# A change to a kernel

A Trainium2 kernel in raw Bass. Each change is traced through the code before it is run; then its result is given, and at the end why.

## The inputs

From the reference program:

~~~python
D_MODEL = 1024
BATCH = 1
SEQ = 512
DEPTH = 2
CHUNK = 64
Q_BLOCK = 128
A_WIDTH = D_MODEL // 2
A_HEADS = 4
A_DK = A_WIDTH // A_HEADS
A_DV = A_WIDTH // A_HEADS
B_WIDTH = D_MODEL - A_WIDTH
B_HEADS = 4
B_HEAD_DIM = B_WIDTH // (2 * B_HEADS)
EVEN_IN = 4 * A_WIDTH + 3 * B_WIDTH
C_HEADS = 16
C_HEAD_DIM = D_MODEL // C_HEADS
ODD_IN = 4 * D_MODEL + C_HEADS
D_FF = -(-8 * D_MODEL // (3 * 256)) * 256
N_EVEN = (DEPTH + 1) // 2
N_ODD = DEPTH // 2
ALPHA = (2 * DEPTH) ** 0.25
BETA = (8 * DEPTH) ** -0.25
MASK_VALUE = -1e30
kernel_name = "hybrid_hgrn2_diffattn_fox_deepnorm"
F32 = jnp.float32
_drawn_inputs = setup_inputs
def setup_inputs(seed: int = 0) -> dict:
    key = jax.random.key(seed)
    ks = jax.random.split(key, 21)
    nrm = lambda k, shape, s: jax.random.normal(k, shape, F32) * s
    d_in = D_MODEL ** -0.5
    return {
        "x": nrm(ks[0], (BATCH, SEQ, D_MODEL), 1.0),
        "even_w_in": nrm(ks[1], (N_EVEN, D_MODEL, EVEN_IN), d_in),
        "even_w_out": nrm(ks[2], (N_EVEN, D_MODEL, D_MODEL), d_in * BETA),
        "hgrn_lb_logits": nrm(ks[3], (N_EVEN, A_WIDTH), 0.1),
        "diff_lq1": nrm(ks[4], (N_EVEN, B_HEAD_DIM), 0.1),
        "diff_lk1": nrm(ks[5], (N_EVEN, B_HEAD_DIM), 0.1),
        "diff_lq2": nrm(ks[6], (N_EVEN, B_HEAD_DIM), 0.1),
        "diff_lk2": nrm(ks[7], (N_EVEN, B_HEAD_DIM), 0.1),
        "hgrn_norm_g": 1.0 + nrm(ks[8], (N_EVEN, A_DV), 0.02),
        "diff_norm_g": 1.0 + nrm(ks[9], (N_EVEN, 2 * B_HEAD_DIM), 0.02),
        "fox_w_in": nrm(ks[10], (N_ODD, D_MODEL, ODD_IN), d_in),
        "fox_w_out": nrm(ks[11], (N_ODD, D_MODEL, D_MODEL), d_in * BETA),
        "fox_b_f": 2.0 + nrm(ks[12], (N_ODD, C_HEADS), 0.1),
        "fox_qnorm_g": 1.0 + nrm(ks[13], (N_ODD, C_HEAD_DIM), 0.02),
        "fox_knorm_g": 1.0 + nrm(ks[14], (N_ODD, C_HEAD_DIM), 0.02),
        "ffn_w1": nrm(ks[15], (DEPTH, D_MODEL, 2 * D_FF), d_in),
        "ffn_w2": nrm(ks[16], (DEPTH, D_FF, D_MODEL), D_FF ** -0.5 * BETA),
        "ln1_g": 1.0 + nrm(ks[17], (DEPTH, D_MODEL), 0.02),
        "ln1_b": nrm(ks[18], (DEPTH, D_MODEL), 0.02),
        "ln2_g": 1.0 + nrm(ks[19], (DEPTH, D_MODEL), 0.02),
        "ln2_b": nrm(ks[20], (DEPTH, D_MODEL), 0.02),
    }
def setup_inputs(seed=0):
    import zlib
    import numpy as np
    out = dict(_drawn_inputs(seed))
    spreads = {}
    factors = {'diff_lq1': 3.054,
     'diff_lk1': 8.0,
     'diff_lq2': 8.0,
     'diff_lk2': 3.491,
     'hgrn_norm_g': 8.0,
     'diff_norm_g': 8.0,
     'fox_b_f': 64.0,
     'fox_qnorm_g': 8.0,
     'fox_knorm_g': 8.0}
    for name, (base, spread) in spreads.items():
        noise = np.random.default_rng([zlib.crc32(name.encode()), seed]).standard_normal(out[name].shape)
        drawn = base * np.exp(spread * noise) if base else spread * noise
        out[name] = __import__('jax').numpy.asarray(drawn.astype(out[name].dtype))
    for name, factor in factors.items():
        out[name] = (out[name] * factor).astype(out[name].dtype)
    return out
~~~

## The kernel

This version passes the check below. Parts that the changes do not touch are left out, as marked.

~~~python
import math
from contextlib import ExitStack
import concourse.bass as bass
from concourse import mybir
F32 = mybir.dt.float32
F32R = mybir.dt.float32r
BF16 = mybir.dt.bfloat16
U16 = mybir.dt.uint16
ALU = mybir.AluOpType
ACT = mybir.ActivationFunctionType
AX_X = mybir.AxisListType.X
P = 128
D = 1024
TS = 512
NT = TS // P
KD = D // P
DEPTH = 2
AH = 4
FH = 16
HD = 64
# ... lines 21 to 35 left out
PAIRS = FH // 2
# ... lines 37 to 39 left out
def weight_chunks(w):
# ... lines 41 to 46 left out
    def heads_major(stage, m, i, k0):
        rows = m[k0 * P:(k0 + KD // 2) * P, :].rearrange("(k p) n -> p k n", p=P)
# ... lines 49 to 97 left out
def build(nc, w, out):
# ... lines 99 to 102 left out
    with ExitStack() as ctx:
# ... lines 104 to 123 left out
        ident_bf = place("ident_bf", [P], BF16, 2)
        fox_mask = place("fox_mask", [P], BF16, 2)
        diff_mask = place("diff_mask", [P], BF16, 2)
        level_mask = place("level_mask", [len(LEVELS), P], BF16, 2)
        small = place("small", [48], F32, 4)
        eps_ln = place("eps_ln", [8], F32, 4)
        pick = place("pick", [FH], BF16, 2)
# ... lines 131 to 166 left out
        qk, e = take("qk", [2, 2, 2, TS], F32, 0)
# ... lines 168 to 173 left out
        p_fox, e = take("p_fox", [3, 2, TS], F32, e)
# ... lines 175 to 181 left out
        c_rows = at("c_rows", [P, TS], BF16, arena + 4 * e)
# ... lines 183 to 186 left out
        banks = ctx.enter_context(nc.psum_tensor("banks", [P, 8, 512], F32))
        psum = [banks[:, b, :] for b in range(8)]
        def sem(name):
            return ctx.enter_context(nc.semaphore(name))
# ... lines 191 to 202 left out
        S = {}
# ... lines 204 to 206 left out
        named("zeros", "norm_done", "o_ready", "up_lo", "fox_lo", "first_in", "first_hi", "first_lo", "oe_normed", "oe_z", "oe_hi", "oe_lo", "od_hi", "od_lo", "var_ready", "root_ready", "silu_done", "h_hi", "h_lo", "h_mul",
# ... lines 208 to 211 left out
              "fmax", "fexp", "fnorm", "fpT_a", "fpT_b", "c_split", "c_in", "o_gated", "o_hi", "o_lo")
        chunk_used = {}
        PAIR = {(t, t): t for t in range(NT)} | {(0, 1): 4, (2, 3): 5, (0, 2): 6, (0, 3): 7, (1, 2): 8, (1, 3): 9}
        uses, bank_count, last = {}, [0] * 8, [None] * 8
# ... lines 216 to 218 left out
        consts = [(masks_f32, w["c_masks"]),
# ... lines 220 to 225 left out
                  (gains[0:FH, 6:7], w["fox_b_f"].rearrange("o d -> d o")),
                  (gains[0:FH, 2:4], w["c_ones"][0:FH, :]),
# ... lines 228 to 230 left out
        lam_loads = [(lam_rows[:, i * HD:(i + 1) * HD], w[n][0:1, :].to_broadcast([P, HD]))
                     for i, n in enumerate(("diff_lq1", "diff_lk1", "diff_lq2", "diff_lk2"))]
# ... lines 233 to 253 left out
        for i, (c, p) in enumerate(mixed):
# ... lines 255 to 286 left out
                else:
                    out += [(c, p) for c in cs for p in range(PIECES)]
            return out
        F_UNITS = PAIRS * NT
        fox_steps = [(piece, None) for piece in pieces_of(FOX_LEAD)]
        for j, part in enumerate(FOX_PARTS):
            share = [[2, 1] * 4, [2, 1] * 4, [2] * 4 + [1] * 4, [2] * 6 + [0] * 2][j]
            between = pieces_of(part)
            for i, n in enumerate(share):
                mine, between = between[:n], between[n:]
# ... lines 297 to 303 stand in the diff
            c, p = fox_steps[i][0]
            stage = chunks[c][0]
            if stage[3] != "h" or c != stage_chunks[stage][1]:
                return None
            j = int(stage[4])
            return j, p, j * NT + p
        def values_at(i):
            if not 0 <= i < len(fox_steps) or fox_steps[i][0] is None:
                return None
# ... lines 313 to 315 left out
        def gate_at(i):
            if not 0 <= i < len(fox_steps) or fox_steps[i][0] is None:
# ... lines 318 to 323 left out
        def first_step(stage, n=0):
            return [i for i, (piece, _) in enumerate(fox_steps) if piece and piece[0] == stage_chunks[stage][n]][0]
# ... lines 326 to 357 left out
        for at, (c, p) in enumerate(mixed):
# ... lines 359 to 388 left out
        def h_buf(j):
            return psum[4 + j % 2]
        @block.tensor
        def _(pe):
            mm = nc.tensor.matmul
            def open_bank(key, bank, reader):
                if last[bank]:
                    who, count = last[bank]
                    pe.wait_ge(freed[who][bank], count)
                read_count[reader][bank] += 1
                bank_count[bank] += 1
                last[bank] = (reader, read_count[reader][bank])
                uses[key] = (bank, bank_count[bank], reader)
                return psum[bank]
            def close_bank(key, ins):
                ins.then_inc(bank_full[uses[key][0]], 1)
            def used_with_bank(c, key):
                chunk_used[c] = (bank_full[uses[key][0]], uses[key][1])
# ... lines 407 to 416 left out
            def products(acc, l_hi, l_lo, r_hi, r_lo, first, final):
                mm(acc, l_hi, r_lo, start=first, stop=False)
                mm(acc, l_lo, r_hi, start=False, stop=False)
                return mm(acc, l_hi, r_hi, start=False, stop=final)
# ... lines 421 to 423 left out
            def feature_chunk(c, reader):
                stage, _, _ = chunks[c]
                weights_in(c)
                for j, key in enumerate(groups_of(c)):
                    acc = open_bank(key, next_gemm_bank(), reader)
# ... lines 429 to 434 left out
                    close_bank(key, ins)
# ... lines 436 to 438 left out
            def token_chunk(c, reader, src_hi, src_lo, k_base, first, final, width=512, places=None):
# ... lines 440 to 445 left out
                for t in range(NT):
                    key = (stage, t) if not isinstance(final, tuple) else (*final, t)
                    if first:
                        open_bank((stage, "acc", t, c), places[t] if places else next_gemm_bank(), reader)
                        acc_bank[t] = uses[(stage, "acc", t, c)]
                    acc = psum[acc_bank[t][0]][:, 0:width]
                    for k in range(nk):
# ... lines 453 to 455 left out
                        ins = products(acc, src_hi[:, k_base + k, tok], src_lo[:, k_base + k, tok],
                                       hi(c, k * width, width), lo(c, k * width, width),
                                       first and k == 0, bool(final) and k == nk - 1)
                    if final:
                        uses[key] = acc_bank[t]
                        close_bank(key, ins)
# ... lines 462 to 540 left out
            def even_out():
# ... lines 542 to 544 left out
                accs = (6, 7, 3, 0)
# ... lines 546 to 557 left out
                def first(t):
# ... lines 559 to 616 left out
            def fox_out():
# ... lines 618 to 620 left out
                def first(t):
# ... lines 622 to 758 left out
            def opening_chunk(c):
# ... lines 760 to 785 left out
                for j, key in enumerate(keys):
# ... lines 787 to 791 left out
                    close_bank(key, quarter(j, 1, 4))
# ... lines 793 to 796 left out
            def unit_products(u):
                kind, h, n = units[u]
                if kind in MM:
                    acc = open_bank(("unit", u), 4 + nth((*MM, "value"), u) % 4, "dve")
                    pe.wait_ge(S["decayed"], nth(MM, u) + 1)
                k, q = kT[:, h, :], qT[:, h, :]
                if kind == "diag":
                    for t in range(NT):
                        tok = slice(t * P, (t + 1) * P)
                        ins = mm(acc[:, tok], k[:, tok], q[:, tok], start=True, stop=True)
                if kind == "level":
                    z = 2 ** n
                    for t in range(NT):
                        tok = slice(t * P, (t + 1) * P)
                        ins = mm(halves(acc[:, tok], z)[:, :, 1, :], k[:, tok], halves(q[:, tok], z)[:, :, 1, :],
                                 start=True, stop=True)
                if kind == "near":
                    for i, t in enumerate((0, 2)):
                        ins = mm(acc[:, i * P:(i + 1) * P], k[:, t * P:(t + 1) * P], q[:, (t + 1) * P:(t + 2) * P],
                                 start=True, stop=True)
                if kind == "far":
                    for t in range(2):
                        ins = mm(acc[:, 2 * t * P:2 * (t + 1) * P], k[:, t * P:(t + 1) * P], q[:, 2 * P:4 * P],
                                 start=True, stop=True)
                if kind in MM:
                    close_bank(("unit", u), ins)
                if kind == "value":
                    acc = open_bank(("value", h), 4 + nth((*MM, "value"), u) % 4, "act")
                    pe.wait_ge(S["merge_done"], nth(MM, unit_of("far", h)) + 1)
                    pe.wait_ge(S["i_done"], NT)
                    for t in range(NT):
                        for s in range(t + 1):
                            ins = mm(acc[:, t * P:(t + 1) * P], scT[:, h % 2, PAIR[(s, t)], :],
                                     iv[:, s, h * P:(h + 1) * P], start=s == 0, stop=s == t)
                    close_bank(("value", h), ins)
# ... lines 832 to 849 left out
            def recurrent_out():
                c, places = chunk_at("out0"), (0, 1, 4, 5)
                weights_in(c)
                for t in range(NT):
                    key, tok = ("out0", "acc", t, c), slice(t * P, (t + 1) * P)
                    open_bank(key, places[t], "dve")
                    acc_bank[t] = uses[key]
                    for k0 in (0, 2):
                        pe.wait_ge(S["oe_hi"], k0 + 2)
                        pe.wait_ge(S["oe_lo"], k0 + 2)
                        for k in (k0, k0 + 1):
                            ins = products(psum[places[t]][:, :], o_hi_e[:, k, tok], o_lo_e[:, k, tok],
# ... lines 862 to 866 left out
            def turn_gated(h):
                pe.wait_ge(S["oe_normed"], NT)
                acc = open_bank(("oe", h), uses[("a_g", h)][0], "dve")
                for t in range(NT):
                    ins = nc.tensor.transpose(acc[:, t * P:(t + 1) * P], o_even[:, t, h * P:(h + 1) * P], ident[:, :])
                close_bank(("oe", h), ins)
            def diff_values(u):
# ... lines 874 to 877 left out
                bank = uses[("a_g", 2)][0] if u == SPARE_BANK_UNIT else 7 if u == N - 1 else 3
                acc = open_bank(("diff", u), bank, "dve")
                for j in range(i + 1):
                    ins = mm(acc[:, 0:P], pT_diff[:, u % 2, j * P:(j + 1) * P], bv[:, j, h * P:(h + 1) * P],
                             start=j == 0, stop=j == i)
                close_bank(("diff", u), ins)
            def map_scores(u):
                h, i = u // NT, u % NT
                n = (i + 1) * P
                maps = [open_bank(("score", u, m), 4 + 2 * (u % 2) + m, "act") for m in range(2)]
                for m, acc in enumerate(maps):
                    rows = slice(m * HD, (m + 1) * HD)
                    mm(acc[:, 0:n], bqT[rows, h, i * P:(i + 1) * P], bkT[rows, h, 0:n], start=True, stop=False)
            def map_masks(u):
                n = (u % NT + 1) * P
                for m in range(2):
                    b = 4 + 2 * (u % 2) + m
                    close_bank(("score", u, m), mm(psum[b][:, n - P:n], ident_bf[:, :], diff_mask[:, :],
                                                   start=False, stop=True))
            for s in range(N + 2):
# ... lines 898 to 909 left out
                if 2 <= s < N + 2:
# ... lines 911 to 913 left out
                    acc = open_bank(("pT", u), 2, "act")
# ... lines 915 to 917 left out
                    close_bank(("pT", u), ins)
# ... lines 919 to 927 left out
                if gate_of(s, 1) is not None and gate_of(s, 1) < AH - 1:
# ... lines 929 to 931 left out
            def turn_heads(j, t, n):
                pe.wait_ge(S["qn_done"], n + 1)
                key = ("heads", n)
                acc = open_bank(key, 3, "act")
                for i in range(4):
                    ins = nc.tensor.transpose(acc[:, i * P:(i + 1) * P], qn[:, n % 2, i * P:(i + 1) * P], ident[:, :])
                close_bank(key, ins)
            def pair_scores(s):
                pair, i = s // NT, s % NT
                j, n = s // PART_UNITS, (i + 1) * P
                if s == 0:
                    pe.wait_ge(S["c_in"], 16 * 6)
# ... lines 944 to 962 stand in the diff
                    acc = open_bank(("fT", u, m), 3 + m, ("act", "dve")[m])
                    for j in range(u % NT + 1):
                        ins = nc.tensor.transpose(acc[:, j * P:(j + 1) * P], p_fox[:, u % 3, m, j * P:(j + 1) * P],
                                                  ident[:, :])
                    close_bank(("fT", u, m), ins)
            def pair_values(u):
                pair, i = u // NT, u % NT
                pe.wait_ge(S["fpT_a"], u + 1)
                pe.wait_ge(S["fpT_b"], u + 1)
                bank = 5 if u == F_UNITS - 1 else 2
                if i == 0 or pair == PAIRS - 1:
                    open_bank(("fv", u), bank, "dve")
                else:
                    bank_count[2] += 1
                    uses[("fv", u)] = (2, bank_count[2], "dve")
                tok = slice(i * P, (i + 1) * P)
                for j in range(i + 1):
                    for m in range(2):
                        h = 2 * pair + m
                        ins = mm(psum[bank][m * HD:(m + 1) * HD, tok], v_all[:, j, h * HD:(h + 1) * HD],
                                 pT_fox[:, u % 2, m, j * P:(j + 1) * P], start=j == 0, stop=j == i)
                close_bank(("fv", u), ins)
            def values_of(s):
                if s >= F_UNITS - 1:
# ... lines 987 to 989 left out
            for i, (piece, s) in enumerate(fox_steps):
# ... lines 991 to 1001 left out
                    next(running[stage])
                if heads_at(i - TURN_LAG):
                    turn_heads(*heads_at(i - TURN_LAG))
                if s is None:
                    continue
                if F_UNITS - 2 <= s < F_UNITS + 2:
                    if s == F_UNITS - 2:
                        for gen in running.values():
                            drain(gen)
# ... lines 1011 to 1021 stand in the diff
                    for u in values_of(s):
                        pair_values(u)
            gemm_banks[0] = 4
            fox_out()
            swiglu(1)
        @block.sync
        def _(sp):
            def load(c, which=slice(None)):
                if c >= RAW:
                    sp.wait_ge(lo_ready, c - RAW + 1)
                for off, src, a, b, *pitch in chunks[c][1][which]:
# ... lines 1033 to 1036 left out
                    first = c == 0 and off == 0
                    sp.dma_start(dst, src).then_inc(S["first_in"] if first else w_loaded[c % RAW], 16)
# ... lines 1039 to 1052 left out
            def ffn_rows(l):
                sp.wait_ge(*chunk_used[stage_chunks[f"down{l}"][6]])
                for i, name in enumerate(("ln2_g", "ln2_b")):
                    sp.dma_start(rows_ffn[:, i, :], w[name][l:l + 1, :].to_broadcast([P, D])).then_inc(rows_in[l], 16)
            for c in range(2, len(chunks)):
                if c == stage_chunks["down0"][-1] + 1:
                    ffn_rows(0)
                for l in range(DEPTH):
                    if c == chunk_at(("out0", "up1")[l]):
# ... lines 1062 to 1064 left out
                        else:
                            sp.wait_ge(S["fexp"], F_UNITS)
                        for i, name in enumerate(("ln1_g", "ln1_b")):
                            sp.dma_start(norm_rows[2 * l][:, i, :], w[name][l:l + 1, :].to_broadcast([P, D])
                                         ).then_inc(rows_in[l], 16)
                if c == chunk_at("foxh1", 1) + 1:
                    sp.wait_ge(S["c_split"], 1)
                    for k in range(3):
                        sp.dma_start(c_rows[k * FH:(k + 1) * FH, :], c_parts[0:FH, k, :]).then_inc(S["c_in"], 16)
# ... lines 1074 to 1083 left out
        def _(pool):
            for c, (_, _, size) in enumerate(chunks):
# ... lines 1086 to 1108 left out
        def reader_of(eng, counts):
            def full(key):
                bank, n, _ = uses[key]
                eng.wait_ge(bank_full[bank], n)
                return psum[bank]
            def chain(ins, s):
                ins.then_inc(s, 1)
                counts[id(s)] = counts.get(id(s), 0) + 1
                eng.wait_ge(s, counts[id(s)])
            return full, chain
        @block.scalar
        def _(act):
            counts = {}
            full, chain = reader_of(act, counts)
            step = lambda ins: chain(ins, act_step)
            release = lambda ins, key: chain(ins, freed["act"][uses[key][0]])
            fn = nc.scalar.activation
# ... lines 1126 to 1128 left out
            for c, (_, loads, _) in enumerate(chunks):
                loaded[c % RAW] += 16 * (len(loads) if c else 1)
                need.append(loaded[c % RAW])
            def hi_upto(n):
                while rounded[0] < min(n, len(chunks)):
# ... lines 1134 to 1138 left out
                    chain(fn(w_hi[c % RING][:, 0:size], w_raw[c % RAW][:, 0:size], ACT.Copy), hi_ready)
                    rounded[0] += 1
            def split_hi(tag, t, rounds=(0, 1)):
                for r in rounds:
                    acc = full((tag, t, r))
                    dst = xT_hi[:, 4 * r:4 * r + 4, t * P:(t + 1) * P]
                    src = acc[:, :].rearrange("p (k n) -> p k n", k=4)
                    if tag == "o0":
                        chain(fn(dst, src, ACT.Copy, scale=gains[:, 1:2]), S["od_hi"])
                    else:
                        chain(fn(dst, src, ACT.Copy), T_hi)
            def root(dst, src, arg_sem, n, done, scale=1.0, bias=0.0):
                act.wait_ge(arg_sem, n)
                step(fn(dst, src, ACT.Ln, scale=scale, bias=bias))
                chain(fn(dst, dst, ACT.Exp, scale=-0.5), done)
            def evac(key, dst, src_fn, func=ACT.Copy, scale=1.0):
                acc = full(key)
                release(fn(dst, src_fn(acc), func, scale=scale), key)
# ... lines 1157 to 1159 left out
            chain(fn(w_hi[0][:, 0:half], w_raw[0][:, 0:half], ACT.Copy), S["first_hi"])
# ... lines 1161 to 1165 left out
            chain(fn(w_hi[0][:, half:SLOT], w_raw[0][:, half:SLOT], ACT.Copy), hi_ready)
# ... lines 1167 to 1171 left out
            chain(fn(small[:, 0:2], small[:, 0:2], ACT.Exp), S["lam_exp"])
            chain(fn(small[:, 16:20], small[:, 16:20], ACT.Exp), S["lam_exp"])
# ... lines 1174 to 1182 left out
            def unit_act(u):
                kind, h, n = units[u]
                if kind == "value":
                    acc = full(("value", h))
# ... lines 1187 to 1223 left out
            for s in range(N + 4):
# ... lines 1225 to 1241 left out
                if s < N:
# ... lines 1243 to 1248 left out
                    if s >= 3:
                        bank, cnt, _ = uses[("pT", s - 3)]
                        act.wait_ge(bank_full[bank], cnt)
                    for m in range(2):
                        act.wait_ge(S["max_done"], s + 1)
                        key = ("score", s, m)
                        acc = full(key)
                        c = 24 + 4 * (s % 2) + m
                        ins = fn(p_map[:, s % 3, m, 0:n], acc[:, 0:n], ACT.Exp, bias=small[:, c:c + 1],
                                 accum_out=small[:, c + 2:c + 3])
                        release(ins, key)
# ... lines 1260 to 1263 left out
                if h is not None:
                    chain(fn(a_gate[:, h, :], full(("a_g", h))[:, :], ACT.Tanh, scale=0.5), S["gate_done"])
# ... lines 1266 to 1308 left out
            def ln_root(step_n, t):
                root(stats[:, t, 14:15], stats[:, t, 13:14], S["ln_arg"], step_n * NT + t + 1, S["ln_done"],
                     bias=eps_ln[:, 0:1])
# ... lines 1312 to 1326 left out
            def swiglu_act(l):
                for j, c in enumerate(stage_chunks[f"up{l}"]):
                    hi_upto(c + 2)
                    acc = full((f"up{l}", j, 0))
                    release(fn(silu_buf(j), acc[:, :], ACT.Silu), (f"up{l}", j, 0))
                    act.sem_inc(S["silu_done"], 1)
                    hi_upto(c + 3)
                    if j >= 1:
                        act.wait_ge(S["h_mul"], l * NF + j)
                        chain(fn(hT_hi[:, j - 1, :], h_buf(j - 1), ACT.Copy), S["h_hi"])
                act.wait_ge(S["h_mul"], l * NF + NF)
                chain(fn(hT_hi[:, NF - 1, :], h_buf(NF - 1), ACT.Copy), S["h_hi"])
# ... lines 1339 to 1343 left out
            def out_hi(f, tok=slice(0, TS), n=0):
                act.wait_ge(S["o_gated"], f + n + 1)
                dst = o_hi4[:, f, tok] if f < 4 else xT_hi[:, f, tok]
                chain(fn(dst, oT[:, f, tok], ACT.Copy, scale=0.5), S["o_hi"])
            def prob_copy(u):
                n = (u % NT + 1) * P
                acc = full(("fT", u, 0))
                if u >= 2:
                    full(("fv", u - 2))
                release(fn(pT_fox[:, u % 2, 0, 0:n], acc[:, 0:n], ACT.Copy), ("fT", u, 0))
                act.sem_inc(S["fpT_a"], 1)
            def turned_heads(j, t, n):
                acc = full(("heads", n))
                for part in range(2):
                    dst = qk[:, j % 2, part, :, t * P:(t + 1) * P]
                    src = acc[:, 256 * part:256 * (part + 1)].rearrange("p (k n) -> p k n", k=2)
                    ins = fn(dst, src, ACT.Copy, scale=gains[:, 4 + part:5 + part])
                    if part == 0:
                        step(ins)
                release(ins, ("heads", n))
                act.sem_inc(S["qk_done"], 1)
            for i, (piece, s) in enumerate(fox_steps):
# ... lines 1366 to 1372 left out
                if heads_at(i - 1):
# ... lines 1374 to 1377 left out
                    chain(fn(sq[:, :], q_raw[:, n % 2, :], ACT.Square), S["sq_done"])
# ... lines 1379 to 1386 left out
                if i == 2 * NT:
                    act.wait_ge(S["f_arg"], 1)
                    step(fn(gate_T[0:FH, 1, :], gate_T[0:FH, 1, :], ACT.Exp))
                if i == 2 * NT + 1:
                    nc.scalar.preload_act_table_set("natural_log")
                    chain(fn(gate_T[0:FH, 1, :], gate_T[0:FH, 1, :], ACT.Ln, bias=gains[0:FH, 2:3]), S["f_ln"])
                    nc.scalar.preload_act_table_set(LN_EXP)
                if i == 2 * NT + 3:
                    act.wait_ge(S["c_split"], 1)
                    for k in range(3):
                        nc.scalar.dma_start(c_rows[HD + k * FH:HD + (k + 1) * FH, :], c_parts[0:FH, k, :]
                                            ).then_inc(S["c_in"], 16)
                f = gate_at(i - 1)
                if f is not None:
                    if f >= 2:
                        act.wait_ge(S["o_gated"], f - 1)
                    evac((f"foxg{f // 2}", f % 2), gT[:, f % 2, :], whole, ACT.Tanh, 0.5)
                    act.sem_inc(S["g_done"], 1)
                    if f == 2:
                        out_hi(0)
                    if 2 <= f <= 4:
                        out_hi(f - 1)
# ... lines 1409 to 1429 stand in the diff
                if s == F_UNITS - 1:
                    out_hi(PAIRS - 2)
                if s == F_UNITS - 2:
                    hi_upto(stage_chunks["out1"][2] + 1)
                if s == F_UNITS + 2:
                    hi_upto(stage_chunks["out1"][3] + 1)
                if s is not None and s >= F_UNITS - 1:
                    t = s - (F_UNITS - 1)
                    out_hi(PAIRS - 1, slice(t * P, (t + 1) * P), t)
# ... lines 1439 to 1445 left out
        def _(dve):
            counts = {}
            full, chain = reader_of(dve, counts)
            step = lambda ins: chain(ins, dve_step)
            release = lambda ins, key: chain(ins, freed["dve"][uses[key][0]])
# ... lines 1451 to 1453 left out
            def split_lo(tag, t, rounds=(0, 1)):
                for r in rounds:
                    split[0] += 1
                    acc = full((tag, t, r))
# ... lines 1458 to 1462 left out
                    release(tt(dst, src, high, ALU.subtract), (tag, t, r))
                    dve.sem_inc(T_lo, 1)
            def split_mixed(t):
                acc = full(("o0", t, 1))
# ... lines 1467 to 1470 left out
                release(ins, ("o0", t, 1))
# ... lines 1472 to 1486 left out
            step(v.tensor_copy(ident_bf[:, :], ident[:, :]))
            step(v.memset(eps_ln[:, 0:1], 1e-5))
            step(v.memset(eps_ln[:, 1:2], 1e-6))
            step(v.tensor_copy(fox_mask[:, :], masks_f32[:, 0, :]))
# ... lines 1491 to 1493 left out
            for m in range(2):
                dots = bv[:, 3, (4 + m) * HD:(5 + m) * HD]
                step(tt(dots, lam4[:, 2 * m, :], lam4[:, 2 * m + 1, :], ALU.mult))
                step(v.tensor_reduce(small[:, m:m + 1], dots, AX_X, ALU.add))
            lg = gains[:, 8:12]
            step(tt(small[:, 16:20], lg, lg, ALU.subtract))
# ... lines 1500 to 1502 left out
            for half in (slice(0, 3 * FH), slice(HD, HD + 3 * FH)):
                one = [ident_bf[half, half.start + k * FH:half.start + (k + 1) * FH] for k in range(3)]
                step(tt(pick[half, :], one[0], one[1], ALU.add))
                step(tt(pick[half, :], pick[half, :], one[2], ALU.add))
            dve.sem_inc(S["lam_arg"], 1)
            dve.wait_ge(S["lam_exp"], 2)
            step(tt(small[:, 2:3], small[:, 1:2], small[:, 0:1], ALU.subtract))
            step(ts(small[:, 2:3], small[:, 2:3], -LAM_INIT, None, ALU.add))
            step(v.reciprocal(small[:, 20:24], small[:, 16:20]))
            step(tt(small[:, 16:20], small[:, 16:20], small[:, 20:24], ALU.mult))
            step(tt(small[:, 8:12], small[:, 16:20], small[:, 16:20], ALU.subtract))
            step(ts(small[:, 12:16], small[:, 8:12], -1.0, 1.0, ALU.mult, ALU.add))
            dve.wait_ge(S["sig_done"], 1)
            for h in range(AH):
                step(ts(fT[:, h, :], kT[:, h, :], small[:, 12 + h:13 + h], small[:, 8 + h:9 + h], ALU.mult, ALU.add))
                step(ts(kT[:, h, :], fT[:, h, :], -1.0, 1.0, ALU.mult, ALU.add))
            def multiplied(kind, h, n=0):
                bank, cnt, _ = uses[("unit", unit_of(kind, h, n))]
                dve.wait_ge(bank_full[bank], cnt)
            def widen(h, z):
# ... lines 1523 to 1525 left out
                tt(q, q, seg[:, :, 0:1].to_broadcast([P, nb, z]), ALU.mult)
                tt(k, k, seg[:, :, 1:2].to_broadcast([P, nb, z]), ALU.mult)
# ... lines 1528 to 1550 left out
            def merge(u):
                kind, h, n = units[u]
                if kind in MM:
                    acc = full(("unit", u))
                    dst = scT[:, h % 2, 0:4, :]
                    src = acc[:, :].rearrange("p (t n) -> p t n", t=NT)
                    if kind == "diag":
                        if h >= 2:
                            bank, cnt, _ = uses[("value", h - 2)]
                            dve.wait_ge(bank_full[bank], cnt)
                        ins = tt(dst, src, ident[:, None, :].to_broadcast([P, NT, P]), ALU.mult)
                    elif kind == "level":
                        z = 2 ** n
                        m = LEVELS.index(z)
                        mask = level_mask[:, m:m + 1, :].bitcast(U16).to_broadcast([P, NT, P])
# ... lines 1566 to 1570 left out
                    release(ins, ("unit", u))
# ... lines 1572 to 1578 left out
            def norm_heads(t, part, done):
                o = o_even[:, t, 512 * part:512 * (part + 1)].rearrange("p (h d) -> p h d", h=AH)
                chain(tt(o, o, stats[:, t, 8:12].unsqueeze(2).to_broadcast([P, AH, P]), ALU.mult), done)
# ... lines 1582 to 1589 left out
            for s in range(N + 4):
# ... lines 1591 to 1613 left out
                if 1 <= s <= N:
# ... lines 1615 to 1619 left out
                    step(v.reciprocal(inv, small[:, c:c + 2]))
                    step(stt(part, inv[:, 1:2], small[:, 2:3], small[:, c:c + 1], ALU.mult, ALU.mult))
# ... lines 1622 to 1628 left out
                if h is not None:
# ... lines 1630 to 1633 left out
                if h is not None:
                    y = a_gate[:, h, :]
                    release(stt(y, full(("oe", h))[:, :], gains[:, 0:1], y, ALU.mult, ALU.mult), ("oe", h))
# ... lines 1637 to 1640 left out
            def add_left(key, t, half):
                xs = x_res[:, t, half * 512:(half + 1) * 512]
                release(stt(xs, xs, ALPHA, full(key)[:, :], ALU.mult, ALU.add), key)
                step(v.bn_stats(stats[:, t, 6 * half:6 * half + 6], xs))
            def add_last(key, t):
                left = x_res[:, t, 512:1024]
                release(stt(left, left, ALPHA, full(key)[:, :], ALU.mult, ALU.add), key)
                for q in range(2):
                    xs = x_res[:, t, 512 + 256 * q:768 + 256 * q]
                    release(tt(xs, xs, full(("last", q))[:, 0:256], ALU.add), ("last", q))
                    step(v.bn_stats(small[:, 12 + 6 * q:18 + 6 * q], xs))
            def norm_tile(tag, name, n, t, within=None):
                st = stats[:, t, :]
                if tag == "n2_1" and t == NT - 1:
                    add_last((*name, 1, t), t)
                    chain(v.bn_aggr(st[:, 12:14], small[:, 0:24]), S["ln_arg"])
# ... lines 1657 to 1662 left out
                gain, bias = (norm_rows[n][:, i, :] for i in range(2))
# ... lines 1664 to 1670 left out
                if tag == "n2_1" and t == NT - 1:
                    for cols in (slice(0, D // 2), slice(D // 2, D)):
                        chain(stt(xs[:, cols], xs[:, cols], r, bias[:, cols], ALU.mult, ALU.add), S["norm_done"])
                    return
                chain(stt(xs, xs, r, bias, ALU.mult, ALU.add), S["norm_done"])
# ... lines 1676 to 1709 left out
            def swiglu_dve(l):
                for j in range(NF):
# ... lines 1712 to 1714 left out
                    acc = full((f"up{l}", j, 1))
                    release(tt(h_buf(j), silu_buf(j), acc[:, :], ALU.mult), (f"up{l}", j, 1))
# ... lines 1717 to 1722 left out
                if l == 1:
                    for q in range(2):
                        step(v.bn_stats(small[:, 6 * q:6 * q + 6], x_res[:, NT - 1, 256 * q:256 * (q + 1)]))
# ... lines 1726 to 1739 left out
            def square_sums(j, t, n):
                dve.wait_ge(S["sq_done"], n + 1)
                m = fox_ms[:, n % 2, :, :]
                chain(v.tensor_reduce(m[:, 0, :], sq[:, :].rearrange("p (h d) -> p h d", h=8), AX_X, ALU.add),
                      S["qsum"])
            def fox_heads(j, t, n):
# ... lines 1746 to 1751 left out
                if n >= 2:
                    full(("heads", n - 2))
                chain(tt(qn[:, n % 2, :].rearrange("p (h d) -> p h d", h=8),
                         q_raw[:, n % 2, :].rearrange("p (h d) -> p h d", h=8),
                         m[:, 1, :].unsqueeze(2).to_broadcast([P, 8, HD]), ALU.mult), S["qn_done"])
# ... lines 1757 to 1764 left out
            for i, (piece, s) in enumerate(fox_steps):
# ... lines 1766 to 1769 left out
                if i == 2 * NT:
                    z, e = gate_T[0:FH, 0, :], gate_T[0:FH, 1, :]
                    release(ts(z, full("fox_f")[0:FH, :], gains[0:FH, 6:7], None, ALU.add), "fox_f")
                    chain(stt(e, z, -1.0, z, ALU.mult, ALU.min), S["f_arg"])
                    step(ts(z, z, 0.0, None, ALU.min))
                if i == 2 * NT + 2:
                    dve.wait_ge(S["f_ln"], 1)
                    step(v.tensor_tensor_scan(z, z, e, 0.0, ALU.add, ALU.subtract))
                    parts = [c_parts[0:FH, k, :] for k in range(3)]
                    step(ts(parts[0], z, -1.0, None, ALU.mult))
                    step(stt(z, z, -1.0, parts[0], ALU.mult, ALU.subtract))
                    step(v.tensor_copy(parts[1], z))
# ... lines 1782 to 1801 stand in the diff
                    dve.wait_ge(S["fexp"], u + 1)
                    step(v.reciprocal(small[:, 32 + c:34 + c], small[:, 24 + c:26 + c]))
                    for m in range(2):
                        p = p_fox[:, u % 3, m, 0:n]
                        ins = ts(p, p, small[:, 32 + c + m:33 + c + m], None, ALU.mult)
                        chain(ins, S["fnorm"] if m else dve_step)
                if s is not None and 2 <= s < F_UNITS + 2:
                    u = s - 2
                    n = (u % NT + 1) * P
                    acc = full(("fT", u, 1))
                    if u >= 2:
                        full(("fv", u - 2))
                    release(v.tensor_copy(pT_fox[:, u % 2, 1, 0:n], acc[:, 0:n]), ("fT", u, 1))
                    dve.sem_inc(S["fpT_b"], 1)
                if s is not None and s >= 3:
                    u = s - 3
                    pair, t = u // NT, u % NT
                    if pair == PAIRS - 1 or t == NT - 1:
                        acc = full(("fv", u))
                    if pair == PAIRS - 1:
                        tok = slice(t * P, (t + 1) * P)
                        release(out_gate(pair, acc[:, tok], tok), ("fv", u))
# ... lines 1824 to 1828 left out
                        out_lo(pair, tok, t)
                    elif t == NT - 1 and pair == PAIRS - 2:
                        release(out_gate(pair, acc[:, :]), ("fv", u))
                        dve.sem_inc(S["o_gated"], 1)
                    elif t == NT - 1:
                        release(v.tensor_copy(oT[:, pair, :], acc[:, :]), ("fv", u))
                f = gate_at(i - 1)
                if f is not None and f <= 5:
# ... lines 1837 to 1839 left out
                if f is not None and 2 <= f <= 4:
# ... lines 1841 to 1846 left out
def _constants():
# ... lines 1848 to 1852 left out
    for n, z in enumerate(LEVELS):
# ... lines 1854 to 1857 left out
    for n, z in enumerate(LEVELS):
# ... lines 1859 to 1884 left out
~~~

## The check

Each version is built for the chip and then run in the instruction-level simulator with its race detector on. The run must end, and the outputs must be finite and agree with the reference within bounds. A version can fail by a data race, a semaphore race, a deadlock, NaN or inf, wrong values, a read of memory that it has not written, or a refusal by the build. The simulator fills memory that was never written with NaN and refuses most reads of bytes that still belong to an earlier tile.

## Change 1, to the kernel above

~~~diff
--- before.py
+++ after.py
@@ -297,7 +297,10 @@
                 fox_steps.append((mine[0] if mine else None, PART_UNITS * j + i))
                 fox_steps += [(piece, None) for piece in mine[1:]]
         fox_steps += [(None, F_UNITS + i) for i in range(3)]
-        SCORE_BANKS = [(5, 6), (5, 7), (6, 7)]
+        SCORE_BANKS = [(5, 6), (5, 6), (5, 7), (6, 7)]
+        def score_cols(s):
+            first = P if s % NT == 1 else 0
+            return first, first + (s % NT + 1) * P
         def heads_at(i):
             if not 0 <= i < len(fox_steps) or fox_steps[i][0] is None:
                 return None
@@ -944,19 +947,29 @@
                 if s % PART_UNITS == 0:
                     pe.wait_ge(S["qk_done"], NT * (j + 1))
                     pe.wait_ge(S["v_done"], NT * max(1, j))
-                accs = [open_bank(("fs", s, m), SCORE_BANKS[s % 3][m], "act") for m in range(2)]
+                beg, end = score_cols(s)
+                accs = [psum[b] for b in SCORE_BANKS[i]]
                 for m, acc in enumerate(accs):
                     rows = slice(m * HD, (m + 1) * HD)
-                    mm(acc[:, 0:n], qk[rows, j % 2, 0, pair % 2, i * P:(i + 1) * P], qk[rows, j % 2, 1, pair % 2, 0:n],
-                       start=True, stop=False)
+                    mm(acc[:, beg:end], qk[rows, j % 2, 0, pair % 2, i * P:(i + 1) * P],
+                       qk[rows, j % 2, 1, pair % 2, 0:n], start=i > 0, stop=False)
                 for m, acc in enumerate(accs):
                     h = 2 * pair + m
                     rows = slice(m * HD, m * HD + 3 * FH)
-                    mm(acc[:, 0:n], pick[rows, h:h + 1].to_broadcast([3 * FH, P]), c_rows[rows, 0:n],
-                       start=False, stop=False)
-                for m, acc in enumerate(accs):
-                    close_bank(("fs", s, m), mm(acc[:, n - P:n], ident_bf[:, :], fox_mask[:, :],
-                                                start=False, stop=True))
+                    mm(acc[:, beg:end], pick[rows, h:h + 1].to_broadcast([3 * FH, P]), c_rows[rows, 0:n],
+                       start=False, stop=i == 0)
+            def score_banks(s):
+                for m, b in enumerate(SCORE_BANKS[s % NT]):
+                    if s % NT == 1:
+                        uses[("fs", s, m)] = uses[("fs", s - 1, m)]
+                    else:
+                        open_bank(("fs", s, m), b, "act")
+            def pair_masks(s):
+                end, first = score_cols(s)[1], s % NT == 0
+                for m, b in enumerate(SCORE_BANKS[s % NT]):
+                    ins = mm(psum[b][:, end - P:end], ident_bf[:, :], fox_mask[:, :], start=first, stop=not first)
+                    if not first:
+                        close_bank(("fs", s, m), ins)
             def turn_pair(u):
                 pe.wait_ge(S["fnorm"], u + 1)
                 for m in range(2):
@@ -1011,11 +1024,21 @@
                         pe.wait_ge(S["o_hi"], 4)
                         pe.wait_ge(S["o_lo"], 4)
                     next(first_out[1])
+                if s < F_UNITS and s % NT == 0:
+                    score_banks(s)
+                    pair_masks(s)
+                    pair_scores(s)
+                    score_banks(s + 1)
+                    pair_scores(s + 1)
                 if s < F_UNITS - 1:
                     for u in values_of(s):
                         pair_values(u)
-                if s < F_UNITS:
+                if s < F_UNITS and s % NT == 0:
+                    pair_masks(s + 1)
+                if s < F_UNITS and s % NT > 1:
+                    score_banks(s)
                     pair_scores(s)
+                    pair_masks(s)
                 if 2 <= s < F_UNITS + 2:
                     turn_pair(s - 2)
                 if s >= F_UNITS - 1:
@@ -1409,21 +1432,25 @@
                     if f == PAIRS - 1:
                         out_hi(4)
                         out_hi(5)
-                if s is not None and 2 <= s < F_UNITS - 2:
+                if s is not None and 2 <= s < F_UNITS - 2 and s % NT != 0:
                     prob_copy(s - 2)
                 if s is not None and s < F_UNITS:
                     n = (s % NT + 1) * P
-                    act.wait_ge(S["fmax"], s + 1)
+                    act.wait_ge(S["fmax"], s + 2 if s % NT == 0 else s + 1)
                     if s >= 3:
                         full(("fT", s - 3, 1))
                     for m in range(2):
                         c = 2 * (s % 4) + m
                         key = ("fs", s, m)
-                        ins = fn(p_fox[:, s % 3, m, 0:n], full(key)[:, 0:n], ACT.Exp, bias=small[:, 16 + c:17 + c],
+                        beg, end = score_cols(s)
+                        ins = fn(p_fox[:, s % 3, m, 0:n], full(key)[:, beg:end], ACT.Exp, bias=small[:, 16 + c:17 + c],
                                  accum_out=small[:, 24 + c:25 + c])
-                        release(ins, key)
+                        if s % NT == 0:
+                            step(ins)
+                        else:
+                            release(ins, key)
                     act.sem_inc(S["fexp"], 1)
-                if s is not None and F_UNITS - 2 <= s < F_UNITS + 2:
+                if s is not None and 2 <= s < F_UNITS + 2 and (s % NT == 0 or s >= F_UNITS - 2):
                     prob_copy(s - 2)
                 if heads_at(i - LOAD_LAG) == (3, NT - 1, 4 * NT - 1):
                     nc.scalar.preload_act_table_set("exp_and_others")
@@ -1782,20 +1809,26 @@
                     step(tt(z, z, parts[1], ALU.subtract))
                     chain(v.tensor_copy(parts[2], z), S["c_split"])
                 if s is not None and s < F_UNITS:
-                    n = (s % NT + 1) * P
-                    c = 2 * (s % 4)
-                    if s >= 4:
-                        dve.wait_ge(S["fexp"], s - 3)
+                    if s >= 4 and s % NT != 1:
+                        dve.wait_ge(S["fexp"], s - 2 if s % NT == 0 else s - 3)
                     for m in range(2):
                         full(("fs", s, m))
-                    a, b = SCORE_BANKS[s % 3]
-                    if b - a == 1:
-                        ins = v.tensor_reduce(small[:, 16 + c:18 + c], banks[:, a:b + 1, 0:n], AX_X, ALU.max,
-                                              negate=True)
-                    else:
-                        step(v.tensor_reduce(small[:, 16 + c:17 + c], psum[a][:, 0:n], AX_X, ALU.max, negate=True))
-                        ins = v.tensor_reduce(small[:, 17 + c:18 + c], psum[b][:, 0:n], AX_X, ALU.max, negate=True)
-                    chain(ins, S["fmax"])
+                    a, b = SCORE_BANKS[s % NT]
+                    if s % NT == 0:
+                        for u in (s, s + 1):
+                            beg, end = score_cols(u)
+                            c = 16 + 2 * (u % 4)
+                            chain(v.tensor_reduce(small[:, c:c + 2], banks[:, a:b + 1, beg:end], AX_X, ALU.max,
+                                                  negate=True), S["fmax"])
+                    if s % NT > 1:
+                        n, c = (s % NT + 1) * P, 16 + 2 * (s % 4)
+                        if b - a == 1:
+                            ins = v.tensor_reduce(small[:, c:c + 2], banks[:, a:b + 1, 0:n], AX_X, ALU.max,
+                                                  negate=True)
+                        else:
+                            step(v.tensor_reduce(small[:, c:c + 1], psum[a][:, 0:n], AX_X, ALU.max, negate=True))
+                            ins = v.tensor_reduce(small[:, c + 1:c + 2], psum[b][:, 0:n], AX_X, ALU.max, negate=True)
+                        chain(ins, S["fmax"])
                 if s is not None and 1 <= s <= F_UNITS:
                     u = s - 1
                     n, c = (u % NT + 1) * P, 2 * (u % 4)
~~~

### Trace

1. The hunks, in order.
- Hunk 1: `SCORE_BANKS` gets four entries, indexed by `s % NT`: (5,6), (5,6), (5,7), (6,7). New `score_cols`: tile 0 gives 0:128, tile 1 gives 128:384, tile 2 gives 0:384, tile 3 gives 0:512.
- Hunk 2: `pair_scores` no longer opens or closes banks. Its flags become `start=i > 0` and `stop=i == 0`. New `score_banks` and `pair_masks`. Touches PSUM banks 5 to 7, `uses`, `bank_full`, `freed["act"]`.
- Hunk 3: the TensorE order. Tiles 0 and 1 of a pair are issued together at `s % NT == 0`.
- Hunk 4: ScalarE. `prob_copy` moves behind the Exp at tile 0, the `fmax` wait changes, and tile 0 uses `step` instead of `release`.
- Hunk 5: VectorE. The `fexp` waits change, and both max reductions of tiles 0 and 1 run at tile 0, into `small[:, 16:20]`.

2. Numbers. NT = 4, PAIRS = 8, F_UNITS = 32, so `s % NT` equals `s % 4`. All column ranges end at or below 512, within one bank. `banks[:, 5:7, beg:end]` is the two-bank reduce form with a start of 0 or 128, element aligned.

3. TensorE order in bank 5 at s = 0 (bank 6 is alike, with m = 1):
- a. mask into 0:128, `start=first` true, stop false;
- b. q·k of tile 0 into 0:128, start false;
- c. decay row into 0:128, start false, stop true;
- d. q·k of tile 1 into 128:384, `start=i > 0` true;
- e. decay row into 128:384, start false, stop false;
- f. mask into `end - P:end` = 256:384, start false, stop true, then `close_bank`.

Does d destroy tile 0? The Trainium skill, "PSUM — Partial Sum Buffer", states that the first-matmul flag clears the written-bits of the whole bank but not the data. Columns 0:128 are complete after c and no later matmul touches them before the reads. Write d sets the bits of 128:384 on all four quadrants, so e and f accumulate. Tile 0 holds mask + scores + decay, as does tile 1. The group a to c is closed before d starts.

4. Does `pair_values` between e and f clear those bits? Its bank is `5 if u == F_UNITS - 1 else 2`. That call runs only under `s < F_UNITS - 1`, and the VectorE side pairs values with `u = s - 3`, so u = 31 does not occur there and the bank is 2. The tail of `values_of` is left out. `next(first_out[1])` at s = 30, 31 stands before the score block; its banks are left out.

5. Row tiles. The m = 0 products use partitions from 0, the m = 1 products from 64, and write different banks in every entry. New neighbour: the full-height mask a now precedes the 64-row product b in one bank, and c precedes d with the same rows. The Trainium skill, "TensorE: Matmul & The Clock Gate", states that matmuls start and end in program order; a and b share array rows, so they are not disjoint row tiles.

6. Operands of a. It is issued ahead of `pe.wait_ge(S["c_in"], 16 * 6)` and the `qk_done` wait. It reads only `ident_bf` and `fox_mask`, written by VectorE `step(v.tensor_copy(...))` at the start, before VectorE increments that TensorE waited on in layer 0. Tile 1's products follow the waits of tile 0 and share its j, since the parts run 8 units each (`share` has 8 entries). Moved earlier by one step, they read `qk` already covered by `NT * (j + 1)`.

7. Bank counts. Per pair, bank 5 is opened at tiles 0 and 2, bank 6 at 0 and 3, bank 7 at 2 and 3. Closes: `pair_masks` skips tile 0 and closes tile 1 on banks 5, 6; tile 2 on 5, 7; tile 3 on 6, 7. Two opens and two closes per bank. Tile 1 copies `uses` of tile 0, so `full(("fs", 0, m))` is met by f. Releases: ScalarE releases at tiles 1, 2, 3 only, which gives bank 5 two, bank 6 two, bank 7 two. `read_count` agrees with `freed`.

8. `fmax` count. VectorE chains twice at tile 0, none at tile 1, once at tiles 2 and 3: values 2, 2, 3, 4 after s = 0..3; 30, 30, 31, 32 after s = 28..31. ScalarE waits 2, 2, 3, 4, and 30, 30, 31, 32. Only VectorE increments it, each increment followed by its own wait.

9. Bank collision between readers? ScalarE at tile 0 waits `s + 2`, so both reductions over banks 5 and 6 are finished before its first Exp. VectorE at tile 1 touches no score bank. At tile 2 TensorE waits for the release of bank 5 by the tile 1 Exp (m = 0); the tile 0 Exp came earlier and was waited on by `step`. Bank 7 waits for the previous tile 3. VectorE then reads 5 and 7 while ScalarE may still read 6: different banks. At s = 4, bank 5 waits for tile 2's release and bank 6 for tile 3's, both behind `fmax`.

10. Statistic slots. At s = 4 VectorE overwrites `small[:, 16:18]` and `[:, 18:20]`, last read as bias by units 0 and 1. The wait is `fexp >= s - 2` = 2, which covers both. At s = 6 the slot of unit 2 needs 3 = `s - 3`. At s = 5 nothing is written, so the dropped wait costs nothing. The sums at 24 + c of unit s - 4 are read at VectorE step s - 3, before the chain on `fmax` that ScalarE awaits; for unit 5 that is step 2, ahead of step 4.

11. `prob_copy` coverage. Early branch: s in 2..29 with `s % 4 != 0`. Late branch: s = 4, 8, ..., 28 and 30..33. Each u from 0 to 31 is copied once, in rising order, so `fpT_a` counts as before. `p_fox[s % 3]` is still guarded by `full(("fT", s - 3, 1))`, and `pT_fox` by `full(("fv", u - 2))`.

12. Deadlock at s = 4? TensorE needs the releases of tiles 2 and 3 (ScalarE steps 2, 3). ScalarE step 3 needs `prob_copy(1)`: `turn_pair(1)`, issued at TensorE step 3, needing `fnorm >= 2` from VectorE step 2. It needs `fmax >= 4` from VectorE step 3, which needs TensorE step 3. Between e and f, `pair_values(1)` waits `fpT_a >= 2` (ScalarE step 3) and `fpT_b >= 2` (VectorE step 3), neither dependent on f. The delayed `prob_copy(2)` is needed by `turn_pair(3)` at TensorE step 5 and `pair_values(2)` at TensorE step 6; it needs `turn_pair(2)` from step 4, which waits on `fnorm >= 3` and bank 3 freed by `prob_copy(1)`. Every wait points backwards. At s = 28 the chain is the same, and step 29 issues only values and `turn_pair(27)`.

13. Weighing. Flags, counts, slots and waits all close on printed lines. The riskiest new access is d, a starting matmul into a bank that holds tile 0's unread scores; it is closed by `stop=i == 0` ending tile 0's accumulation first and by `score_cols` giving disjoint columns. Next is the two-reader overlap on banks 5 and 6, closed by `act.wait_ge(S["fmax"], s + 2 ...)`. The left-out tail of `values_of` and the banks of `first_out` remain unexamined. The version is expected to pass.

Verdict before the run: it passes the check (chance of passing: 82 in 100).

### Result

The version passed the check. It also gave the right result on a Trainium2 chip.

## Why change 1 passed

A near version failed with a data race:

~~~text
PsumBankConflict: PSUM bank conflict (core 0): DVE READ(banks) and the earlier Activation READ(banks) both use PSUM bank 5, partitions 0-31, and nothing orders them: the earlier instruction is Activation instruction #452 and engine DVE is only synchronized with Activation instructions through #451.
Prior Instruction I-10243 : ACT Activation wait:S[bank5_full]>=37 out=[dt.float32@p_fox_99_set+2048:[[3072, 128], [1, 128]], dt.float32@small_67_set+24:[[48, 128], [1, 1]]] in=[dt.float32@banks_set+2560:[[4096, 128], [1, 128]], dt.float32@small_67_set+16:[[48, 128], [1, 1]], 1, 0] func=ActivationFunctionType.Exp 
[cut]
~~~

From that version to this one (the hunks that bear on the fault; one other is left out):

~~~diff
--- before.py
+++ after.py
@@ -1437,5 +1437,5 @@
                 if s is not None and s < F_UNITS:
                     n = (s % NT + 1) * P
-                    act.wait_ge(S["fmax"], s + 1)
+                    act.wait_ge(S["fmax"], s + 2 if s % NT == 0 else s + 1)
                     if s >= 3:
                         full(("fT", s - 3, 1))
@@ -1808,19 +1810,24 @@
                     chain(v.tensor_copy(parts[2], z), S["c_split"])
                 if s is not None and s < F_UNITS:
-                    n = (s % NT + 1) * P
-                    c = 2 * (s % 4)
-                    if s >= 4:
-                        dve.wait_ge(S["fexp"], s - 3)
+                    if s >= 4 and s % NT != 1:
+                        dve.wait_ge(S["fexp"], s - 2 if s % NT == 0 else s - 3)
                     for m in range(2):
                         full(("fs", s, m))
                     a, b = SCORE_BANKS[s % NT]
-                    beg, end = score_cols(s)
-                    if b - a == 1:
-                        ins = v.tensor_reduce(small[:, 16 + c:18 + c], banks[:, a:b + 1, beg:end], AX_X, ALU.max,
-                                              negate=True)
-                    else:
-                        step(v.tensor_reduce(small[:, 16 + c:17 + c], psum[a][:, 0:n], AX_X, ALU.max, negate=True))
-                        ins = v.tensor_reduce(small[:, 17 + c:18 + c], psum[b][:, 0:n], AX_X, ALU.max, negate=True)
-                    chain(ins, S["fmax"])
+                    if s % NT == 0:
+                        for u in (s, s + 1):
+                            beg, end = score_cols(u)
+                            c = 16 + 2 * (u % 4)
+                            chain(v.tensor_reduce(small[:, c:c + 2], banks[:, a:b + 1, beg:end], AX_X, ALU.max,
+                                                  negate=True), S["fmax"])
+                    if s % NT > 1:
+                        n, c = (s % NT + 1) * P, 16 + 2 * (s % 4)
+                        if b - a == 1:
+                            ins = v.tensor_reduce(small[:, c:c + 2], banks[:, a:b + 1, 0:n], AX_X, ALU.max,
+                                                  negate=True)
+                        else:
+                            step(v.tensor_reduce(small[:, c:c + 1], psum[a][:, 0:n], AX_X, ALU.max, negate=True))
+                            ins = v.tensor_reduce(small[:, c + 1:c + 2], psum[b][:, 0:n], AX_X, ALU.max, negate=True)
+                        chain(ins, S["fmax"])
                 if s is not None and 1 <= s <= F_UNITS:
                     u = s - 1
~~~

Tiles 0 and 1 of a pair now share banks 5 and 6, in columns 0:128 and 128:384, and two engines read them. The Trainium skill, "PSUM — Partial Sum Buffer", gives the deciding rule: ScalarE and VectorE collide on one bank and quadrant even when both only read, and even on disjoint columns. The message agrees.

The message names an Exp reading `banks_set+2560` (bank 5, column 0, 128 wide) with bias `small_67_set+16`: tile 0, m = 0. `p_fox_99_set+2048` is slot 2, so s is 8 or 20. The VectorE line is cut; it is likely tile 1's max reduction one step later. In the near version `act.wait_ge(S["fmax"], s + 1)` was met by tile 0's reduction alone. VectorE had waited for `fexp` up to s only, while that Exp counts as s + 1. Before the change, consecutive units were opened separately, and TensorE waited on `freed` before reusing a bank.

Here `for u in (s, s + 1)` runs both reductions at tile 0, each chained on `fmax`, and ScalarE waits for `s + 2 if s % NT == 0`. Both VectorE reads finish before the first Exp, and VectorE reads no score bank at tile 1. The near version on a chip: not run.

The trace in hindsight. Step 9 decided it: the `s + 2` wait orders both reductions before the first Exp. Step 13 ranked this second, behind matmul d.

Step 13, "closed by `stop=i == 0`": the PSUM page gives the last-matmul flag no observable effect on hardware. On hardware, what protects columns 0:128 is that no matmul writes them after c and before the reads, as step 3 says.

Step 5, "c precedes d with the same rows": c uses 48 rows (`3 * FH`), d uses 64, from the same start.

Steps 4 and 12 assumed u = s - 3 for the left-out `values_of`; step 6 inferred `PART_UNITS` = 8. The pass and the chip run show no fault from these or from the `first_out` banks for the inputs run; they do not show the left-out lines themselves.

Step 12, "step 29 issues only values and `turn_pair(27)`": the left-out `values_of` gives no values at that step, and `turn_pair(27)` alone holds for the attention block only. `share` is `[2] * 6 + [0] * 2` for the last part and allots two weight pieces to that unit, so TensorE can also issue projection work there.

To carry over. When two results are packed into one PSUM bank and both ScalarE and VectorE read them, check that a semaphore orders every read of one engine against every read of the other in that bank and quadrant. Disjoint columns do not separate them.
